# A change to a kernel

A Trainium2 kernel in raw Bass. Each change is traced through the code before it is run; then its result is given, and at the end why.

## The inputs

From the reference program:

~~~python
D_MODEL = 2048
BATCH = 1
SEQ = 256
DEPTH = 2
HEAD_DIM = 128
N_HEADS = D_MODEL // HEAD_DIM
H_DIFF = N_HEADS // 4
H_FOX = (N_HEADS - H_DIFF) // 2
H_DIL = N_HEADS - H_FOX - H_DIFF
DIFF_QK_DIM = HEAD_DIM // 2
DIFF_V_DIM = HEAD_DIM
DIL_PATTERNS = ((128, 1), (512, 4), (2048, 16))
Q_BLOCK = 128
NUM_BUCKETS = 32
MAX_DISTANCE = 2048
D_FF = 4 * D_MODEL
N_MOD = 6
RMS_EPS = 1e-6
FOX_QKV = 3 * H_FOX * HEAD_DIM
DIL_QKV = 3 * H_DIL * HEAD_DIM
DIFF_QK = 4 * H_DIFF * DIFF_QK_DIM
DIFF_V = H_DIFF * DIFF_V_DIM
P_IN = FOX_QKV + H_FOX + DIL_QKV + DIFF_QK + DIFF_V
SPLIT_IDX = [FOX_QKV, FOX_QKV + H_FOX, FOX_QKV + H_FOX + DIL_QKV, FOX_QKV + H_FOX + DIL_QKV + DIFF_QK]
kernel_name = "hybrid_fox_dilated_diff_adaln"
_drawn_inputs = setup_inputs
def setup_inputs(seed: int = 0) -> dict:
    key = jax.random.key(seed)
    ks = jax.random.split(key, 18)
    f32 = jnp.float32
    nrm = lambda k, shape, s: jax.random.normal(k, shape, f32) * s
    return {
        "x": nrm(ks[0], (BATCH, SEQ, D_MODEL), 1.0),
        "c": nrm(ks[1], (BATCH, D_MODEL), 1.0),
        "w_ada": nrm(ks[2], (DEPTH, D_MODEL, N_MOD * D_MODEL), 0.5 * D_MODEL ** -0.5),
        "b_ada": nrm(ks[3], (DEPTH, N_MOD * D_MODEL), 0.02),
        "norm1_g": 1.0 + nrm(ks[4], (DEPTH, D_MODEL), 0.05),
        "w_in": nrm(ks[5], (DEPTH, D_MODEL, P_IN), D_MODEL ** -0.5),
        "b_forget": 2.0 + nrm(ks[6], (DEPTH, H_FOX), 0.5),
        "lambda_q1": nrm(ks[7], (DEPTH, DIFF_QK_DIM), 0.1),
        "lambda_k1": nrm(ks[8], (DEPTH, DIFF_QK_DIM), 0.1),
        "lambda_q2": nrm(ks[9], (DEPTH, DIFF_QK_DIM), 0.1),
        "lambda_k2": nrm(ks[10], (DEPTH, DIFF_QK_DIM), 0.1),
        "diff_subln_g": 1.0 + nrm(ks[11], (DEPTH, DIFF_V_DIM), 0.05),
        "w_out": nrm(ks[12], (DEPTH, D_MODEL, D_MODEL), D_MODEL ** -0.5),
        "norm2_g": 1.0 + nrm(ks[13], (DEPTH, D_MODEL), 0.05),
        "w_mlp1": nrm(ks[14], (DEPTH, D_MODEL, D_FF), D_MODEL ** -0.5),
        "w_mlp2": nrm(ks[15], (DEPTH, D_FF, D_MODEL), D_FF ** -0.5),
        "rel_table": nrm(ks[16], (NUM_BUCKETS, H_DIL + H_DIFF), 0.5),
        "final_norm_g": 1.0 + nrm(ks[17], (D_MODEL,), 0.05),
    }
def setup_inputs(seed=0):
    import zlib
    import numpy as np
    out = dict(_drawn_inputs(seed))
    spreads = {}
    factors = {'lambda_q1': 3.587,
     'lambda_k1': 5.643,
     'lambda_q2': 8.0,
     'lambda_k2': 7.144,
     'diff_subln_g': 4.45}
    for name, (base, spread) in spreads.items():
        noise = np.random.default_rng([zlib.crc32(name.encode()), seed]).standard_normal(out[name].shape)
        drawn = base * np.exp(spread * noise) if base else spread * noise
        out[name] = __import__('jax').numpy.asarray(drawn.astype(out[name].dtype))
    for name, factor in factors.items():
        out[name] = (out[name] * factor).astype(out[name].dtype)
    return out
~~~

## The kernel

This version passes the check below. Parts that the changes do not touch are left out, as marked.

~~~python
from contextlib import ExitStack
import math
import numpy as np
import concourse.bass as bass
from concourse import mybir
F32 = mybir.dt.float32
F32R = mybir.dt.float32r
ALU = mybir.AluOpType
ACT = mybir.ActivationFunctionType
AX_X = mybir.AxisListType.X
P = 128
D = 2048
S = 256
DEPTH = 2
TB = S // P
KT = D // P
HD = 128
H_FOX, H_DIL, H_DIFF = 6, 6, 4
DQK = 64
# ... lines 20 to 23 left out
TOP = 3e38
NB = H_DIL + H_DIFF
NUM_BUCKETS, MAX_DISTANCE = 32, 2048
N = 512
CH = 8
RING = 4
GROUPS = 48
FF0 = 16
PART = 1024
PAIRS = 8
# ... lines 34 to 37 left out
PAIR_A, PAIR_B, PAIR_T = 0, 2, 4
NORM_BANKS = (4, 5, 2, 3, 6, 7, 4, 5)
B_T, B_Y, B_M = 4, 6, 7
# ... lines 41 to 48 stand in the diff
OUT_ORDER = ([(j, k) for j in (0, 1) for k in range(6)] + [(j, k) for j in (0, 1) for k in (6, 7)]
             + [(j, k) for j in (2, 3) for k in range(CH)])
# ... lines 51 to 76 left out
def trunk(nc, x, c, w_ada, b_ada, norm1_g, w_in, b_forget, lambda_q1, lambda_k1, lambda_q2, lambda_k2,
          diff_subln_g, w_out, norm2_g, w_mlp1, w_mlp2, rel_table, final_norm_g,
          hot, kinds, causal, tri, ident, flip, out):
    with ExitStack() as ctx:
# ... lines 81 to 83 left out
        def sem(name):
            return ctx.enter_context(nc.semaphore(name))
        x_res = sb("x_res", [P, TB, D])
        h_hi, h_lo = sb("h_hi", [P, KT, S], F32R), sb("h_lo", [P, KT, S], F32R)
        u_hi, u_lo = sb("u_hi", [P, KT, S], F32R), sb("u_lo", [P, KT, S], F32R)
        gate = sb("gate", [P, D])
# ... lines 90 to 93 left out
        area = sb("area", [P, 7168])
        bias = sb("bias", [P, NB, S])
        ident_sb, tri_sb = sb("ident_sb", [P, P]), sb("tri_sb", [P, P])
# ... lines 97 to 99 left out
        mods = sb("mods", [P, 2, 2, KT])
        gsc = sb("gsc", [P, KT])
# ... lines 102 to 111 left out
        ps = ctx.enter_context(nc.psum_tensor("ps", [P, 8, 512], F32))
# ... lines 113 to 115 left out
        f_row = area[:, 5376:5632]
        f_one = area[:, 4864:5376].rearrange("p (a n) -> p a n", a=2)
        pair_bias = f_one
# ... lines 119 to 125 stand in the diff
        squares = area[:, 1024:2560], area[:, 2560:3072]
        xn = area[:, 4096:6144].rearrange("p (b t n) -> p b t n", b=2, t=TB)
        h32 = area[:, 6144:7168].rearrange("p (b n) -> p b n", b=2)
# ... lines 129 to 140 left out
        w_used = sem("w_used")
# ... lines 142 to 145 left out
        mod_summed = sem("mod_summed")
        mod_out = sem("mod_out")
        out_act = sem("out_act")
        out_dve = sem("out_dve")
        gated_done = sem("gated_done")
        x_first = sem("x_first")
        sq_done = sem("sq_done")
        stat_sum, stat_ms, stat_rstd = sem("stat_sum"), sem("stat_ms"), sem("stat_rstd")
# ... lines 154 to 160 stand in the diff
        f_turned, f_tok, f_sums, f_copied, f_masked = (sem(k) for k in (
            "f_turned", "f_tok", "f_sums", "f_copied", "f_masked"))
        qk_turned, qk_copied = sem("qk_turned"), sem("qk_copied")
        scored, z_done, exp_done, rden_done, rlam_done, first_scaled, p_done = (sem(k) for k in (
            "scored", "z_done", "exp_done", "rden_done", "rlam_done", "first_scaled", "p_done"))
        p_turned, p_copied, y_done, y_hi, y_lo = (sem(k) for k in ("p_turned", "p_copied", "y_done", "y_hi", "y_lo"))
        ysq_done, yms_done, yrs_done, yn_done, yn_turned, y32_done = (sem(k) for k in (
# ... lines 168 to 174 stand in the diff
        bias_mm, dist_mm, dist_out, dist_saved, flipped_in, bias_out, lam_dot, lam_exp, lam_diff, lam_done = (sem(k) for k in (
            "bias_mm", "dist_mm", "dist_out", "dist_saved", "flipped_in", "bias_out", "lam_dot", "lam_exp", "lam_diff", "lam_done"))
        bias_taken, stood, stood_pool = sem("bias_taken"), sem("stood"), sem("stood_pool")
        y_final, s_out = sem("y_final"), sem("s_out")
        scratch = nc.dram_tensor("bias_by_distance", (NB, 383), F32).ap()
        blocks = bass.AP(tensor=scratch.tensor, offset=scratch.offset, ap=[[1, P], [383, NB], [1, S]])
        def tiles0(l):
# ... lines 182 to 190 stand in the diff
            def load_chunk(q, s, sources):
                sp.wait_ge(w_split, q + 1)
                for lo, width, src in sources:
                    sp.dma_start(w_raw[:, s, :, lo:lo + width], src).then_inc(w_landed[s], 32 // len(sources))
            def load_tile(layer, t, k, col):
                sp.wait_ge(a_done, t + 1)
                sp.dma_start(ada_raw[:, k % 4, :], w_ada[layer, k * P:(k + 1) * P, bass.ds(col, PART)])\
                  .then_inc(a_landed[k % 4], 16)
            def group(q, sources, before, tiles, loaded=0):
                for c in range(loaded, CH):
                    load_chunk(q + c, c % RING, sources(c))
                    counts, first, tile = before if c < 4 else tiles
                    at = c + 4 if c < 4 else c - 4
                    for n in range(first + sum(counts[:at]), first + sum(counts[:at + 1])):
                        tile(n)
# ... lines 206 to 246 left out
            for l in range(DEPTH):
# ... lines 248 to 251 left out
                t0 = tiles0(l)
# ... lines 253 to 266 left out
                group(chunk_no(l, 11), two(wi, COL_DIFF + 512 + S, COL_DIFF + 1024 + S), none, (TILES_11, 0, tile_c))
                tiles_c = TILES_11 + TILES_OUT
                for s, (j, k) in enumerate(OUT_ORDER):
# ... lines 270 to 290 stand in the diff
                t, j = n % TB, n // TB
                sp.wait_ge(y_final, n + 1)
                sp.dma_start(out[0, t * P:(t + 1) * P, N * j:N * j + N], x_res[:, t, N * j:N * j + N]).then_inc(s_out, 16)
            sp.wait_ge(s_out, 16 * 4 * TB)
        @block.gpsimd
        def _(pool):
            pool.sem_inc(w_split, RING)
            pool.sem_inc(w_used, RING)
# ... lines 299 to 305 left out
            def start_part(n, slot, free, layer, col):
                if free is not None:
                    pool.wait_ge(mod_summed, free)
                    pool.sem_inc(stood_pool, 1)
                pool.memset(ada_acc[:, slot, :], 0.0).then_inc(acc_zeroed, 1)
                pool.wait_ge(acc_zeroed, n + 1)
                pool.dma_start(ada_acc[0:1, slot, :], b_ada[layer:layer + 1, bass.ds(col, PART)]).then_inc(acc_bias[slot], 16)
# ... lines 313 to 319 left out
            for l in range(DEPTH):
                n0 = tiles0(l) // 16
# ... lines 322 to 327 left out
                with pool.Fori(0, 3) as i:
                    start_part(n0 + 1 + i, 1, n0 + 1 + i, l, 3 * D + PART * i)
                start_part(n0 + 4, 0, n0 + 3, l, 2 * D + PART)
                start_part(n0 + 5, 1, n0 + 4, l, 4 * D + PART)
# ... lines 332 to 345 stand in the diff
        def _(act):
            def round_chunk(q, s, turn):
                act.wait_ge(w_landed[s], 32 * turn)
                act.wait_ge(w_used, q + 1)
                act.activation(w_hi[:, s], w_raw[:, s], ACT.Copy).then_inc(w_rounded, 1)
            def group(l, g, side, take_out, last=False):
# ... lines 352 to 363 left out
            def mod_row(n, col):
                act.wait_ge(mod_summed, n + 1)
                act.activation(gate[:, bass.ds(col, N)], ps[:, B_Y, :], ACT.Copy)
                act.activation(gate[:, bass.ds(col + N, N)], ps[:, B_M, :], ACT.Copy).then_inc(mod_out, 1)
# ... lines 368 to 371 left out
            def qk_copy(pair, scale):
                act.wait_ge(qk_turned, pair + 1)
                act.activation(q_t, ps[:, B_T, :], ACT.Copy, scale=scale)
                act.activation(k_t, ps[:, B_T + 1, :], ACT.Copy).then_inc(qk_copied, 1)
            def exps(pair, maps):
                act.wait_ge(z_done, pair + 1)
                for m in range(maps):
                    for b in range(TB):
                        r = z[:, m, P * b:P + 2 * P * b]
                        last = act.activation(r, r, ACT.Exp, scale=-1.0, bias=low[:, 2 * m + b:2 * m + b + 1],
                                              accum_out=den[:, 2 * m + b:2 * m + b + 1])
                last.then_inc(exp_done, 1)
            def p_copy(pair):
                act.wait_ge(p_turned, pair + 1)
                act.activation(p_t[:, 0, :], ps[:, B_T, 0:384], ACT.Copy)
                act.activation(p_t[:, 1, :], ps[:, B_T + 1, 0:384], ACT.Copy).then_inc(p_copied, 1)
# ... lines 388 to 391 left out
            def y_squares(pair):
                act.wait_ge(y_done, pair + 1)
                for m in range(4):
                    last = act.activation(y32[:, m * P:(m + 1) * P], ps[:, B_Y, m * P:(m + 1) * P], ACT.Square,
                                          accum_out=yss[:, m:m + 1])
                last.then_inc(ysq_done, 1)
            def y_gain(l, n, k):
                act.wait_ge(yn_turned, n + 1)
                act.activation(y32, ps[:, B_M, :], ACT.Copy, scale=sub_col[:, l:l + 1]).then_inc(y32_done, 1)
                act.wait_ge(y32_done, n + 1)
                act.activation(u_hi[:, k:k + 2, :], y32.rearrange("p (a n) -> p a n", a=2), ACT.Copy).then_inc(y_hi, 1)
            def squares_ahead(n, groups):
                act.wait_ge(out_dve, groups)
                for t in range(TB):
                    if t:
                        act.wait_ge(sq_done, 4 * n + 1)
                    act.activation(squares[0], x_res[:, t, 0:3 * N], ACT.Square, accum_out=ssq[:, t, 0:1]).then_inc(sq_done, 1)
            def squares_rest(n, firsts, groups):
                for t in range(TB):
                    if t == 0:
                        act.wait_ge(x_first, firsts)
                    else:
                        act.wait_ge(out_dve, groups)
                    act.wait_ge(sq_done, 4 * n + 2 + t)
                    act.activation(squares[1], x_res[:, t, 3 * N:D], ACT.Square, accum_out=ssq[:, t, 1:2]).then_inc(sq_done, 1)
# ... lines 417 to 431 stand in the diff
            act.activation(cols[:], ps[:, B_T, 0:80], ACT.Copy).then_inc(cols_done, 1)
            act.wait_ge(lam_dot, 1)
# ... lines 434 to 445 left out
            for n in range(4):
                if n == 3:
                    for s in range(RING):
                        round_chunk(s, s, 1)
                mod_column(n, mods[:, 0, n // 2, 8 * (n % 2):8 * (n % 2) + 8])
# ... lines 451 to 458 stand in the diff
                    act.activation(wf_hi[:], wf_raw[:], ACT.Copy).then_inc(wf_rounded, 1)
                def log_forget():
# ... lines 461 to 463 left out
                    act.activation(fe, fa, ACT.Exp, scale=-1.0).then_inc(f_e, 1)
                    act.wait_ge(f_e, l + 1)
                    act.activation(fl, fe, ACT.Ln, bias=1.0).then_inc(f_l, 1)
# ... lines 467 to 474 left out
                with act.Fori(0, 3) as i:
# ... lines 476 to 478 left out
                    group(l, 3 * i + 2, mixer(2 * i + pair0, 2 * i), lambda: qkv_out(l, 3 * i + 2, 2, PAIR_B))
                    group(l, 3 * i + 3, mixer(2 * i + (pair0 + 1), 2 * i + H_FOX), lambda: qkv_out(l, 3 * i + 3, 0, PAIR_A))
                    mods2 = mods[:, 1].rearrange("p a k -> p (a k)")
# ... lines 482 to 500 stand in the diff
                    for j in range(8):
                        def squared():
                            for b in range(2):
                                u = 8 * f + (2 * (j - 1) + b)
                                act.wait_ge(relu_turned, u + 1)
                                act.wait_ge(u_split, u + 1)
                                act.activation(u32[:, b, :], ps[:, B_T + b, :], ACT.Square).then_inc(u32_done, 1)
                                act.wait_ge(u32_done, u + 1)
# ... lines 509 to 511 left out
                        def relu():
                            act.wait_ge(w_used, 8 * CH * i + (RING + chunk_no(l, FF0) + 8 * CH * first + CH * (j + 1)))
                            bank = PAIR_A if j % 2 == 0 else PAIR_B
# ... lines 515 to 538 stand in the diff
                dve.wait_ge(w_rounded, q + 1)
                dve.tensor_tensor(w_lo[:, s], w_raw[:, s], w_hi[:, s].bitcast(F32), ALU.subtract).then_inc(w_split, 1)
            def sum_tile(t, k, slot, parts):
                dve.wait_ge(a_landed[k % 4], 4 * t + 16 * (k // 4 + 1))
                if k == 0:
                    dve.wait_ge(acc_bias[slot], 16 * parts)
                dve.wait_ge(a_done, t + k + 4)
                dve.scalar_tensor_tensor(out=ada_acc[:, slot, :], in0=ada_raw[:, k % 4, :], scalar=cols[:, k:k + 1],
                                         in1=ada_acc[:, slot, :], op0=ALU.mult, op1=ALU.add).then_inc(a_done, 1)
            def group(l, g, counts, tile, side, take_out, last=False):
# ... lines 549 to 580 left out
            def diff_weights(l, pair, n):
# ... lines 582 to 592 left out
                for m in range(2):
                    for b in range(TB):
                        at = slice(P * b, P + 2 * P * b)
                        last = dve.scalar_tensor_tensor(out=z[:, m, at], in0=z[:, 2 + m, at],
# ... lines 597 to 603 left out
            def y_norm(n):
                dve.wait_ge(ysq_done, n + 1)
                dve.tensor_scalar(yms[:], yss[:], 1.0 / HD, EPS, ALU.mult, ALU.add).then_inc(yms_done, 1)
                dve.wait_ge(yrs_done, n + 1)
                for m in range(4):
                    last = dve.tensor_scalar(y32[:, m * P:(m + 1) * P], ps[:, B_Y, m * P:(m + 1) * P], yrs[:, m:m + 1],
                                             None, ALU.mult)
                last.then_inc(yn_done, 1)
            def y_split_diff(pair, k):
# ... lines 613 to 619 stand in the diff
                for t in range(TB):
# ... lines 621 to 627 stand in the diff
                dve.wait_ge(sq_done, 4 * n + 4)
                dve.tensor_tensor(ssum[:], ssq[:, :, 0], ssq[:, :, 1], ALU.add).then_inc(stat_sum, 1)
                dve.wait_ge(stat_sum, n + 1)
                dve.tensor_scalar(msq[:], ssum[:], 1.0 / D, EPS, ALU.mult, ALU.add).then_inc(stat_ms, 1)
            def scale_piece(n, s):
                if s == 0:
                    dve.wait_ge(stat_rstd, n + 1)
                if s >= 2:
                    dve.wait_ge(xt_done, 8 * n + 2 * s - 2)
                for t in range(TB):
                    last = dve.tensor_scalar(xn[:, s % 2, t, :], x_res[:, t, N * s:N * s + N], rstd[:, t:t + 1],
                                             None, ALU.mult)
                last.then_inc(xn_done, 1)
            def gain_scale(n, parts):
                dve.wait_ge(mod_out, parts)
                gain = cols[:, 16 + 32 * (n % 2) + KT * (n // 2):32 + 32 * (n % 2) + KT * (n // 2)]
# ... lines 644 to 650 stand in the diff
            def norm(n, parts):
                gain_scale(n, parts)
# ... lines 653 to 657 left out
            dve.wait_ge(s_lam, 16 * 4 * DEPTH)
            for a in range(2):
                for l in range(DEPTH):
                    last = dve.tensor_tensor_reduce(lam_junk[:, 2 * a + l], lam_sb[:, 2 * a, l], lam_sb[:, 2 * a + 1, l],
# ... lines 662 to 672 left out
            for t in range(START_TILES):
# ... lines 674 to 679 left out
                    scale_piece(0, 1)
                if t in range(54, 54 + RING):
# ... lines 682 to 688 stand in the diff
                else:
                    gain_scale(0, n0)
# ... lines 691 to 709 left out
                with dve.Fori(0, 3) as i:
                    def tile_b(first):
                        return lambda m: sum_tile(16 * i + (t0 + 16), first + m, 1, i + (in1 + 1))
                    def own_rows():
                        dve.wait_ge(f_copied, l + 1)
                        for a in range(2):
                            last = dve.tensor_scalar(f_one[0:H_FOX, a, :], f_row[0:H_FOX, :],
# ... lines 717 to 729 left out
                def tile_c(m):
                    if m < 16:
                        sum_tile(t0 + 64, m, 0, in0 + 2)
                    else:
# ... lines 734 to 764 stand in the diff
                                u, k = 8 * f + (2 * (j - 1) + b), 4 * (j - 1) + 2 * b
                                dve.wait_ge(u_rounded, u + 1)
# ... lines 767 to 806 stand in the diff
                else:
                    for i in range(2):
                        quarter(2, i)
            norm_stats(2 * DEPTH)
            dve.wait_ge(s_fin, 16)
            dve.wait_ge(stat_rstd, 2 * DEPTH + 1)
# ... lines 813 to 818 left out
        def _(pe):
# ... lines 820 to 829 left out
            def group(q, hi, lo, bank, side={}, ahead={}):
                for c in range(CH):
                    if c in ahead:
                        ahead[c]()
                    multiply(q + c, c % RING, c, hi, lo, bank, c == 0, c == CH - 1)
                    if c in side:
                        side[c]()
            def sum_columns(n, slot):
                pe.wait_ge(a_done, 16 * n + 20)
                if not (isinstance(n, int) and n == 0):
                    pe.wait_ge(mod_out, n)
                for m in range(8):
                    mm = pe.matmul(ps[:, B_M, m:m + 1], ada_acc[:, slot, m * P:(m + 1) * P], ones[:, 0:1], start=True, stop=True)
                mm.then_inc(mod_summed, 1)
            def sum_rows(n, slot):
                pe.wait_ge(a_done, 16 * n + 20)
                pe.wait_ge(mod_out, n)
                pe.matmul(ps[:, B_Y, :], ones[:, 0:P], ada_acc[:, slot, 0:N], start=True, stop=True)
                pe.matmul(ps[:, B_M, :], ones[:, 0:P], ada_acc[:, slot, N:2 * N], start=True, stop=True).then_inc(mod_summed, 1)
            def turn_piece(n, s, parts):
                pe.wait_ge(xn_done, 4 * n + s + 1)
# ... lines 851 to 857 stand in the diff
                            col = (2 * u + a) * P
                            mm = pe.transpose(ps[:, NORM_BANKS[2 * s + u], a * S + t * P:a * S + (t + 1) * P],
                                              xn[:, s % 2, t, col:col + P], ident_sb[:])
                    mm.then_inc(xt_done, 1)
            def need_h(n):
                return {c: (lambda c=c: pe.wait_ge(h_split, 8 * n + c + 1)) for c in range(CH)}
            def turn_qk(pair, outs, q, k):
                pe.wait_ge(out_act, outs)
                for b, (slot, col) in enumerate((q, k)):
                    for a in range(2):
                        for t in range(TB):
                            mm = pe.transpose(ps[:, B_T + b, a * S + t * P:a * S + (t + 1) * P],
# ... lines 870 to 900 left out
            def turn_p(pair):
                pe.wait_ge(p_done, pair + 1)
                for a in range(2):
                    for n in range(3):
                        mm = pe.transpose(ps[:, B_T + a, n * P:(n + 1) * P], z[:, a, n * P:(n + 1) * P], ident_sb[:])
                mm.then_inc(p_turned, 1)
# ... lines 907 to 922 left out
            def turn_y(n):
                pe.wait_ge(yn_done, n + 1)
                for m in range(4):
                    mm = pe.transpose(ps[:, B_M, m * P:(m + 1) * P], y32[:, m * P:(m + 1) * P], ident_sb[:])
                mm.then_inc(yn_turned, 1)
# ... lines 928 to 943 left out
            for l in range(DEPTH):
# ... lines 945 to 973 left out
                with pe.Fori(0, 3) as i:
# ... lines 975 to 987 left out
                    group(q + 2 * CH, h_hi, h_lo, PAIR_T, {6: shift_scale})
                pair = pair0 + 6
# ... lines 990 to 999 stand in the diff
                    bank = PAIR_A if j % 2 == 0 else PAIR_B
                    if k == 0:
                        if j < 2:
# ... lines 1003 to 1048 stand in the diff
    import concourse.bacc as bacc
    from concourse.bass_utils import run_bass_kernel_spmd
    nc = bacc.Bacc("TRN2", target_bir_lowering=False, num_devices=1)
# ... lines 1052 to 1059 left out
~~~

## The check

Each version is built for the chip and then run in the instruction-level simulator with its race detector on. The run must end, and the outputs must be finite and agree with the reference within bounds. A version can fail by a data race, a semaphore race, a deadlock, NaN or inf, wrong values, a read of memory that it has not written, or a refusal by the build. The simulator fills memory that was never written with NaN and refuses most reads of bytes that still belong to an earlier tile.

## Change 1, to the kernel above

~~~diff
--- before.py
+++ after.py
@@ -41,8 +41,9 @@
 TILES_0, TILES_1 = [1] * 8, [2] * 4 + [0] * 4
 TILES_B = [[1] * 6 + [0] * 2, [1] * 6 + [0] * 2, [1] * 4 + [0] * 4]
 TILES_11 = [1] * 6 + [0] * 2
-TILES_OUT = [1] * 10 + [0] * 6 + [1] * 8 + [2] * 4 + [0] * 4
-TILES_GATE2, TILES_NEXT = [1, 0, 1, 0] + [0] * 4, [1] * 4 + [0] * 4
+TILES_OUT = [1] * 10 + [0] * 5 + [1, 1] + [1] * 11 + [2, 1] + [0] * 2
+TILES_GATE2 = [[1] * 6 + [0] * 2, [1] * 5 + [0] * 3, [1] * 5 + [0] * 3] * 2 + [[0] * 8] * 2
+TILES_NEXT = [1, 0] * 4
 START_TILES = 64
 OWN_TILES = 128
 PARTS = (START_TILES + OWN_TILES) // 16 * DEPTH
@@ -119,7 +120,6 @@
         p_t = area[:, 5632:6400].rearrange("p (a n) -> p a n", a=2)
         y32 = area[:, 6400:6912]
         fx, fa, fe, fl, fm, lf = (area[0:H_FOX, 3072 + S * n:3072 + S * (n + 1)] for n in range(6))
-        mlp_acc = area[:, 0:4096].rearrange("p (t n) -> p t n", t=TB)
         u_tok = area[:, 4096:5120].rearrange("p (t n) -> p t n", t=TB)
         u32 = area[:, 5120:6144].rearrange("p (b n) -> p b n", b=2)
         gated = area[:, 0:1024].rearrange("p (t n) -> p t n", t=TB)
@@ -154,7 +154,8 @@
         gsc_done = sem("gsc_done")
         xn_done = sem("xn_done")
         xt_done = sem("xt_done")
-        h32_done, h_rounded, h_split = sem("h32_done"), sem("h_rounded"), sem("h_split")
+        h_even, h_odd = sem("h_even"), sem("h_odd")
+        h_rounded, h_split = sem("h_rounded"), sem("h_split")
         wf_landed, wf_rounded, wf_split = sem("wf_landed"), sem("wf_rounded"), sem("wf_split")
         f_logits, f_x, f_a, f_e, f_l, f_min, f_log = (sem(k) for k in (
             "f_logits", "f_x", "f_a", "f_e", "f_l", "f_min", "f_log"))
@@ -168,7 +169,6 @@
             "ysq_done", "yms_done", "yrs_done", "yn_done", "yn_turned", "y32_done"))
         relu_done, relu_turned, u32_done, u_rounded, u_split = (sem(k) for k in (
             "relu_done", "relu_turned", "u32_done", "u_rounded", "u_split"))
-        acc_clear, acc_gated, acc_added = sem("acc_clear"), sem("acc_gated"), sem("acc_added")
         s_const, s_rows, s_x, s_lam, s_small, s_fin = (sem(k) for k in (
             "s_const", "s_rows", "s_x", "s_lam", "s_small", "s_fin"))
         fill_done, rows_turned, cols_done = sem("fill_done"), sem("rows_turned"), sem("cols_done")
@@ -182,9 +182,7 @@
             return START_TILES + l * (OWN_TILES + START_TILES)
         def chunk_no(l, g):
             return CH * (GROUPS * l + g)
-        W_IN_GROUPS, DVE_GROUPS, GATED_GROUPS = 12, 20, 12
-        def dve_before(l, f):
-            return DVE_GROUPS * l + 4 + 4 * f
+        W_IN_GROUPS, GATED = 12, 20
         block = ctx.enter_context(nc.Block())
         @block.sync
         def _(sp):
@@ -270,21 +268,21 @@
                     load_chunk(chunk_no(l, 12) + s, s % RING, [(0, N, wo[:, 2 * k:2 * k + 2, N * j:N * j + N])])
                     for n in range(sum(tiles_c[:s + 4]), sum(tiles_c[:s + 5])):
                         tile_c(n)
-                for first in (0, 2):
-                    counts = TILES_NEXT if first else TILES_GATE2
-                    counts = [0] * 8 if first and l == DEPTH - 1 else counts
-                    with sp.Fori(0, 2) as i:
-                        def tile_e(n):
-                            if first:
-                                load_tile(l + 1, t0 + OWN_TILES + 32 * i + n, n % 16, D * i + PART * (n // 16))
-                            else:
-                                load_tile(l, t0 + 96 + 16 * i + n, n, 5 * D + PART * i)
-                        for j in range(8):
-                            if j < 4:
-                                src = lambda c: [(0, N, w1[:, 2 * c:2 * c + 2, bass.ds(D * i + (D * first + N * j), N)])]
-                            else:
-                                src = lambda c: [(0, N, w2[:, bass.ds(KT * i + (KT * first + 2 * c), 2), N * (j - 4):N * (j - 3)])]
-                            group(chunk_no(l, FF0) + 8 * CH * (first + i) + CH * j, src, none, (counts, sum(counts) * j, tile_e))
+                def quarter(f, before, counts, tile):
+                    for j in range(8):
+                        if j < 4:
+                            src = lambda c: [(0, N, w1[:, 2 * c:2 * c + 2, bass.ds(D * f + N * j, N)])]
+                        else:
+                            src = lambda c: [(0, N, w2[:, bass.ds(KT * f + 2 * c, 2), N * (j - 4):N * (j - 3)])]
+                        group(chunk_no(l, FF0) + 8 * CH * f + CH * j, src,
+                              (counts[j - 1], sum(map(sum, counts[:j - 1])), tile) if j else before,
+                              (counts[j], sum(map(sum, counts[:j])), tile))
+                quarter(0, none, TILES_GATE2,
+                        lambda n: load_tile(l, t0 + 96 + n, n % 16, 5 * D + PART * (n // 16)))
+                quarter(1, none, [none[0]] * 8, None)
+                with sp.Fori(0, 2) as i:
+                    quarter(i + 2, none, [TILES_NEXT if l < DEPTH - 1 else none[0]] * 8,
+                            lambda n: load_tile(l + 1, t0 + OWN_TILES + 32 * i + n, n % 16, D * i + PART * (n // 16)))
             sp.wait_ge(mod_summed, PARTS)
             sp.dma_start(final_g, final_norm_g.rearrange("(a n) -> a n", a=1).to_broadcast([P, D])).then_inc(s_fin, 16)
             for n in range(4 * TB):
@@ -332,14 +330,12 @@
                 for a in range(2):
                     pool.wait_ge(yms_done, 2 * l + a + 1)
                     pool.tensor_tensor(yrs[:], yms[:], half_neg[:], ALU.pow).then_inc(yrs_done, 1)
+                start_part(n0 + 6, 0, n0 + 5, l, 5 * D)
+                start_part(n0 + 7, 1, n0 + 6, l, 5 * D + PART)
                 inv_rms(2 * l + 1)
-                pool.wait_ge(h_split, 8 * (2 * l + 2))
-                pool.memset(mlp_acc, 0.0).then_inc(acc_clear, 1)
-                with pool.Fori(0, 2) as i:
-                    start_part(n0 + 6 + i, 0, n0 + 6 + i, l, 5 * D + PART * i)
                 if l < DEPTH - 1:
                     with pool.Fori(0, 2) as i:
-                        start_part(n0 + 8 + 2 * i, 0, n0 + 8 + 2 * i, l + 1, D * i)
+                        start_part(n0 + 8 + 2 * i, 0, n0 + 7 + 2 * i, l + 1, D * i)
                         start_part(n0 + 9 + 2 * i, 1, n0 + 8 + 2 * i, l + 1, D * i + PART)
             inv_rms(2 * DEPTH)
         @block.scalar
@@ -417,15 +413,18 @@
             def build_h(n):
                 act.wait_ge(gsc_done, n + 1)
                 for u in range(8):
-                    act.wait_ge(xt_done, 8 * n + u + 1)
-                    if u >= 2:
-                        act.wait_ge(h_split, 8 * n + u - 1)
-                    for a in range(2):
-                        k = 2 * u + a
-                        last = act.activation(h32[:, u % 2, a * S:(a + 1) * S], ps[:, NORM_BANKS[u], a * S:(a + 1) * S],
-                                              ACT.Identity, scale=gsc[:, k:k + 1], bias=mods[:, n % 2, 0, k:k + 1])
-                    last.then_inc(h32_done, 1)
-                    act.wait_ge(h32_done, 8 * n + u + 1)
+                    if u % 2 == 0:
+                        act.wait_ge(xt_done, 8 * n + u + 1)
+                        if u >= 2:
+                            act.wait_ge(h_split, 8 * n + u - 1)
+                        for a in range(2):
+                            k = 2 * u + a
+                            last = act.activation(h32[:, 0, a * S:(a + 1) * S], ps[:, NORM_BANKS[u], a * S:(a + 1) * S],
+                                                  ACT.Identity, scale=gsc[:, k:k + 1], bias=mods[:, n % 2, 0, k:k + 1])
+                        last.then_inc(h_even, 1)
+                        act.wait_ge(h_even, 4 * n + u // 2 + 1)
+                    else:
+                        act.wait_ge(h_odd, 4 * n + u // 2 + 1)
                     act.activation(h_hi[:, 2 * u:2 * u + 2, :], h32[:, u % 2, :].rearrange("p (a n) -> p a n", a=2),
                                    ACT.Copy).then_inc(h_rounded, 1)
             act.wait_ge(rows_turned, 1)
@@ -451,8 +450,8 @@
             for l in range(DEPTH):
                 n0, pair0, last_layer = tiles0(l) // 16, PAIRS * l, l == DEPTH - 1
                 if l:
-                    squares_ahead(2 * l, DVE_GROUPS * l - 1)
-                    squares_rest(2 * l, GATED_GROUPS * l, DVE_GROUPS * l)
+                    squares_ahead(2 * l, GATED * l - 1)
+                    squares_rest(2 * l, GATED * l, GATED * l)
                 build_h(2 * l)
                 def round_forget():
                     act.wait_ge(wf_landed, 16 * (l + 1))
@@ -482,19 +481,20 @@
                     group(l, 3 * i + 4, {5: lambda: mod_column(i + (n0 + 1), mods2[:, bass.ds(8 * i, 8)])},
                           lambda: qkv_out(l, 3 * i + 4, 1, PAIR_T))
                 pair = pair0 + 6
-                group(l, 11, {0: lambda: qk_copy(pair, DQK ** -0.5), 1: lambda: exps(pair, 4), 3: lambda: p_copy(pair),
-                              4: lambda: y_squares(pair), 6: lambda: y_gain(l, 2 * l, 12)},
+                group(l, 11, {0: lambda: qk_copy(pair, DQK ** -0.5), 2: lambda: exps(pair, 4), 5: lambda: p_copy(pair),
+                              6: lambda: y_squares(pair)},
                       lambda: qkv_out(l, 11, 2, PAIR_B))
                 pair = pair0 + 7
-                side = {0: lambda: qk_copy(pair, DQK ** -0.5), 2: lambda: exps(pair, 4), 5: lambda: p_copy(pair),
-                        6: lambda: y_squares(pair), 8: lambda: y_gain(l, 2 * l + 1, 14), 12: lambda: mod_row(n0 + 4, PART),
-                        27: lambda: squares_ahead(2 * l + 1, DVE_GROUPS * l + 3),
+                side = {0: lambda: y_gain(l, 2 * l, 12), 1: lambda: qk_copy(pair, DQK ** -0.5), 4: lambda: exps(pair, 4),
+                        7: lambda: p_copy(pair), 8: lambda: y_squares(pair), 10: lambda: y_gain(l, 2 * l + 1, 14),
+                        12: lambda: mod_row(n0 + 4, PART),
+                        27: lambda: squares_ahead(2 * l + 1, GATED * l + 3),
                         29: lambda: mod_column(n0 + 5, mods2[:, 24:32])}
                 for s in range(32):
                     q = chunk_no(l, 12) + 4 + s
                     round_chunk(q, s % RING, q // RING + 1)
                     side.get(s, lambda: None)()
-                squares_rest(2 * l + 1, GATED_GROUPS * l + 4, DVE_GROUPS * l + 4)
+                squares_rest(2 * l + 1, GATED * l + 4, GATED * l + 4)
                 build_h(2 * l + 1)
                 def quarter(first, i):
                     f = i + (4 * l + first)
@@ -515,24 +515,24 @@
                             act.activation(u_tok[:, 0, :], ps[:, bank, :], ACT.Relu)
                             act.activation(u_tok[:, 1, :], ps[:, bank + 1, :], ACT.Relu).then_inc(relu_done, 1)
                         side = {1: squared} if 1 <= j <= 4 else {}
-                        if j == 7 and not first:
-                            side[5] = lambda: mod_row(i + (n0 + 6), PART * i)
-                        if first and not last_layer and j in (4, 7):
+                        if j in (3, 6) and first == 0:
+                            side[1 if j == 6 else 2] = lambda: mod_row(n0 + 5 + j // 3, PART * (j // 6))
+                        if first == 2 and not last_layer and j in (4, 7):
                             a = j // 7
                             mods1 = mods[:, 0].rearrange("p a k -> p (a k)")
                             side[5 * a] = lambda: mod_column(2 * i + (n0 + 8 + a), mods1[:, bass.ds(16 * i + 8 * a, 8)])
                         group(l, 8 * i + (FF0 + 8 * first + j), side, relu if j < 4 else lambda: None,
                               last=last_layer and first == 2 and j == 7 and isinstance(i, int) and i == 1)
-                with act.Fori(0, 2) as i:
-                    quarter(0, i)
+                quarter(0, 0)
+                quarter(1, 0)
                 if not last_layer:
                     with act.Fori(0, 2) as i:
                         quarter(2, i)
                 else:
                     for i in range(2):
                         quarter(2, i)
-            squares_ahead(2 * DEPTH, DVE_GROUPS * DEPTH - 1)
-            squares_rest(2 * DEPTH, GATED_GROUPS * DEPTH, DVE_GROUPS * DEPTH)
+            squares_ahead(2 * DEPTH, GATED * DEPTH - 1)
+            squares_rest(2 * DEPTH, GATED * DEPTH, GATED * DEPTH)
         @block.vector
         def _(dve):
             def split_chunk(q, s):
@@ -613,7 +613,7 @@
                 dve.wait_ge(y_hi, pair + 1)
                 dve.tensor_tensor(u_lo[:, k:k + 2, :], y32.rearrange("p (a n) -> p a n", a=2),
                                   u_hi[:, k:k + 2, :].bitcast(F32), ALU.subtract).then_inc(y_lo, 1)
-            def add_gated(d, gated_before, used, bank, col):
+            def add_gated(d, used, bank, col):
                 dve.wait_ge(w_used, RING + used)
                 if not (isinstance(d, int) and d == 0):
                     dve.wait_ge(out_dve, d)
@@ -621,7 +621,7 @@
                     dve.tensor_tensor(gated[:, t, :], ps[:, bank + t, :], gate[:, col:col + N], ALU.mult)\
                        .then_inc(gated_done, 1)
                 for t in range(TB):
-                    dve.wait_ge(gated_done, 2 * gated_before + t + 1)
+                    dve.wait_ge(gated_done, 2 * d + (t + 1))
                     dve.tensor_tensor(x_res[:, t, col:col + N], x_res[:, t, col:col + N], gated[:, t, :], ALU.add)\
                        .then_inc((x_first, out_dve)[t], 1)
             def norm_stats(n):
@@ -644,7 +644,18 @@
                 dve.scalar_tensor_tensor(out=gsc[:], in0=mods[:, n % 2, 1, :], scalar=1.0, in1=gain,
                                          op0=ALU.add, op1=ALU.mult).then_inc(gsc_done, 1)
             def lows(n, s):
-                for u in (2 * s, 2 * s + 1):
+                o = 2 * s + 1
+                if s == 0:
+                    dve.wait_ge(gsc_done, n + 1)
+                dve.wait_ge(xt_done, 8 * n + o + 1)
+                if s:
+                    dve.wait_ge(h_split, 8 * n + 2 * s)
+                for a in range(2):
+                    k = 2 * o + a
+                    last = dve.tensor_scalar(h32[:, 1, a * S:(a + 1) * S], ps[:, NORM_BANKS[o], a * S:(a + 1) * S],
+                                             gsc[:, k:k + 1], mods[:, n % 2, 0, k:k + 1], ALU.mult, ALU.add)
+                last.then_inc(h_odd, 1)
+                for u in (2 * s, o):
                     dve.wait_ge(h_rounded, 8 * n + u + 1)
                     dve.tensor_tensor(h_lo[:, 2 * u:2 * u + 2, :], h32[:, u % 2, :].rearrange("p (a n) -> p a n", a=2),
                                       h_hi[:, 2 * u:2 * u + 2, :].bitcast(F32), ALU.subtract).then_inc(h_split, 1)
@@ -682,7 +693,7 @@
                     split_chunk(t - 54, t - 54)
             for l in range(DEPTH):
                 t0, n0, pair0, last_layer = tiles0(l), tiles0(l) // 16, PAIRS * l, l == DEPTH - 1
-                in0, in1 = 2 + 6 * l, 2 + 6 * l
+                in0, in1 = 2 + 5 * l, 2 + 7 * l
                 nothing = lambda: None
                 if l:
                     norm(2 * l, n0)
@@ -734,31 +745,33 @@
                         sum_tile(t0 + 80, m - 16, 1, in1 + 4)
                 pair = pair0 + 6
                 group(l, 11, TILES_11, tile_c,
-                      {1: lambda: (logits(pair, "diff", H_DIL, 4), diff_weights(l, pair, 2 * l)), 4: lambda: y_norm(2 * l),
-                       6: lambda: y_split_diff(pair, 12)}, nothing)
+                      {1: lambda: logits(pair, "diff", H_DIL, 4), 2: lambda: diff_weights(l, pair, 2 * l),
+                       6: lambda: y_norm(2 * l)}, nothing)
                 pair = pair0 + 7
-                d0, x0, q0 = DVE_GROUPS * l, GATED_GROUPS * l, chunk_no(l, 12)
-                side = {2: lambda: (logits(pair, "diff", H_DIL + 2, 4), diff_weights(l, pair, 2 * l + 1)),
-                        6: lambda: y_norm(2 * l + 1), 8: lambda: y_split_diff(pair, 14)}
+                d0, q0 = GATED * l, chunk_no(l, 12)
+                side = {0: lambda: y_split_diff(pair0 + 6, 12), 3: lambda: logits(pair, "diff", H_DIL + 2, 4),
+                        4: lambda: diff_weights(l, pair, 2 * l + 1), 8: lambda: y_norm(2 * l + 1),
+                        10: lambda: y_split_diff(pair, 14)}
                 m = sum(TILES_11)
                 for s in range(32):
-                    if s == 15:
+                    if s == 14:
                         dve.wait_ge(mod_out, n0 + 1)
-                        add_gated(d0, x0, q0 + 14, PAIR_A, 0)
-                        add_gated(d0 + 1, x0 + 1, q0 + 16, PAIR_B, N)
-                    if s == 23:
+                        add_gated(d0, q0 + 14, PAIR_A, 0)
+                    if s == 16:
+                        add_gated(d0 + 1, q0 + 16, PAIR_B, N)
+                    if s == 24:
                         dve.wait_ge(mod_out, n0 + 5)
-                        add_gated(d0 + 2, x0 + 2, q0 + 24, PAIR_A, 2 * N)
+                        add_gated(d0 + 2, q0 + 24, PAIR_A, 2 * N)
                     if s == 31:
-                        add_gated(d0 + 3, x0 + 3, q0 + 32, PAIR_B, 3 * N)
+                        add_gated(d0 + 3, q0 + 32, PAIR_B, 3 * N)
                     split_chunk(q0 + 4 + s, s % RING)
                     for _ in range(TILES_OUT[s]):
                         tile_c(m)
                         m += 1
                     side.get(s, nothing)()
                 norm(2 * l + 1, n0 + 6)
-                def quarter(first, i):
-                    f = i + (4 * l + first)
+                def quarter(f0, i):
+                    f = i + (4 * l + f0)
                     for j in range(8):
                         def split_hidden():
                             for b in range(2):
@@ -767,40 +780,27 @@
                                 dve.tensor_tensor(u_lo[:, k:k + 2, :], u32[:, b, :].rearrange("p (a n) -> p a n", a=2),
                                                   u_hi[:, k:k + 2, :].bitcast(F32), ALU.subtract).then_inc(u_split, 1)
                         def add_up():
-                            d = 4 * i + (DVE_GROUPS * l + 4 + 4 * first + j - 4)
-                            used = 8 * CH * i + (chunk_no(l, FF0) + 8 * CH * first + CH * (j + 1))
-                            bank, col = (PAIR_A if j % 2 == 0 else PAIR_B), N * (j - 4)
-                            if first:
-                                add_gated(d, 4 * i + (GATED_GROUPS * l + j), used, bank, col)
-                                return
-                            dve.wait_ge(w_used, RING + used)
-                            dve.wait_ge(acc_clear, l + 1)
-                            dve.wait_ge(out_dve, d)
-                            for t in range(TB):
-                                last = dve.tensor_tensor(mlp_acc[:, t, col:col + N], ps[:, bank + t, :],
-                                                         mlp_acc[:, t, col:col + N], ALU.add)
-                            last.then_inc(out_dve, 1)
-                        if first:
-                            counts = TILES_NEXT if not last_layer else [0] * 8
+                            if j in (4, 6) and f0 == 0:
+                                dve.wait_ge(mod_out, n0 + 5 + j // 2)
+                            add_gated(4 * i + (GATED * l + 4 * f0 + j),
+                                      8 * CH * i + (chunk_no(l, FF0) + 8 * CH * f0 + CH * (j + 1)),
+                                      PAIR_A if j % 2 == 0 else PAIR_B, N * (j - 4))
+                        if f0 == 0:
+                            counts, first = TILES_GATE2[j], sum(map(sum, TILES_GATE2[:j]))
+                            tile = lambda m: sum_tile(t0 + 96 + 16 * (first + m >= 16), (first + m) % 16,
+                                                      int(first + m >= 16), (in1 + 5 if first + m >= 16 else in0 + 3))
+                        elif f0 == 2 and not last_layer:
+                            counts = TILES_NEXT
                             slot, k0 = j // 4, 4 * (j % 4)
                             tile = lambda m: sum_tile(32 * i + (t0 + OWN_TILES + 16 * slot), k0 + m, slot,
-                                                              i + ((in0, in1)[slot] + 5))
+                                                              i + (in0 + 4, in1 + 6)[slot])
                         else:
-                            counts = TILES_GATE2
-                            tile = lambda m: sum_tile(16 * i + (t0 + 96), 2 * j + m, 0, i + (in0 + 3))
-                        group(l, 8 * i + (FF0 + 8 * first + j), counts, tile,
+                            counts, tile = [0] * 8, None
+                        group(l, 8 * i + (FF0 + 8 * f0 + j), counts, tile,
                               {1: split_hidden} if 1 <= j <= 4 else {}, add_up if j >= 4 else nothing,
-                              last=last_layer and first == 2 and j == 7 and isinstance(i, int) and i == 1)
-                with dve.Fori(0, 2) as i:
-                    quarter(0, i)
-                dve.wait_ge(mod_out, n0 + 8)
-                dve.wait_ge(out_dve, dve_before(l, 2))
-                for t in range(TB):
-                    dve.tensor_tensor(mlp_acc[:, t, :], mlp_acc[:, t, :], gate[:], ALU.mult).then_inc(acc_gated, 1)
-                for t in range(TB):
-                    dve.wait_ge(acc_gated, TB * l + t + 1)
-                    dve.tensor_tensor(x_res[:, t, :], x_res[:, t, :], mlp_acc[:, t, :], ALU.add).then_inc(acc_added, 1)
-                dve.wait_ge(acc_added, TB * (l + 1))
+                              last=last_layer and f0 == 2 and j == 7 and isinstance(i, int) and i == 1)
+                quarter(0, 0)
+                quarter(1, 0)
                 if not last_layer:
                     with dve.Fori(0, 2) as i:
                         quarter(2, i)
@@ -851,7 +851,8 @@
                 if s == 2:
                     pe.wait_ge(mod_out, parts)
                 if s == 3:
-                    pe.wait_ge(h32_done, 8 * n + 2)
+                    pe.wait_ge(h_even, 4 * n + 1)
+                    pe.wait_ge(h_odd, 4 * n + 1)
                 for u in range(2):
                     for a in range(2):
                         for t in range(TB):
@@ -990,10 +991,11 @@
                 pe.wait_ge(out_act, outs + 9)
                 group(chunk_no(l, 11), h_hi, h_lo, PAIR_B, {
                     1: lambda: turn_qk(pair, outs + 11, (0, 0), (0, S)), 2: lambda: score_diff(pair, n0 + 4),
-                    4: lambda: turn_p(pair), 5: lambda: mix_diff(pair, 1, S), 7: lambda: turn_y(2 * l)})
+                    6: lambda: turn_p(pair), 7: lambda: mix_diff(pair, 1, S)})
                 pair = pair0 + 7
-                side = {1: lambda: turn_qk(pair, outs + 12, (1, 0), (2, 0)), 3: lambda: score_diff(pair, n0 + 4),
-                        6: lambda: turn_p(pair), 7: lambda: mix_diff(pair, 2, S), 9: lambda: turn_y(2 * l + 1),
+                side = {1: lambda: turn_y(2 * l), 2: lambda: turn_qk(pair, outs + 12, (1, 0), (2, 0)),
+                        4: lambda: score_diff(pair, n0 + 4), 8: lambda: turn_p(pair), 9: lambda: mix_diff(pair, 2, S),
+                        11: lambda: turn_y(2 * l + 1),
                         13: lambda: (pe.wait_ge(y_lo, pair + 2), sum_rows(n0 + 4, 0)),
                         30: lambda: sum_columns(n0 + 5, 1)}
                 for s, (j, k) in enumerate(OUT_ORDER):
@@ -1003,46 +1005,49 @@
                             pe.wait_ge(out_act, outs + (10 if j == 0 else 12))
                             pe.wait_ge(y_lo, pair0 + 7)
                         else:
-                            pe.wait_ge(out_dve, DVE_GROUPS * l + j - 1)
+                            pe.wait_ge(out_dve, GATED * l + j - 1)
                     if j < 2 and k >= 6:
                         pe.wait_ge(y_lo, pair0 + k + 2)
                     multiply(chunk_no(l, 12) + s, s % RING, k, u_hi, u_lo, bank, k == 0, k == CH - 1)
                     side.get(s, lambda: None)()
                 for s in range(4):
                     turn_piece(2 * l + 1, s, n0 + 6)
-                for first in (0, 2):
-                    with pe.Fori(0, 2) as i:
-                        f = i + (4 * l + first)
-                        before = 4 * i + (DVE_GROUPS * l + 4 + 4 * first)
-                        for j in range(8):
-                            def turn_hidden():
-                                u = 8 * f + 2 * (j - 1)
-                                pe.wait_ge(relu_done, 4 * f + j)
-                                if j > 1:
-                                    pe.wait_ge(u32_done, u)
-                                for b in range(2):
-                                    for a in range(2):
-                                        for t in range(TB):
-                                            col = (2 * b + a) * P
-                                            mm = pe.transpose(ps[:, B_T + b, a * S + t * P:a * S + (t + 1) * P],
-                                                              u_tok[:, t, col:col + P], ident_sb[:])
-                                    mm.then_inc(relu_turned, 1)
-                            ahead, side = need_h(2 * l + 1) if j == 0 and not first else {}, {}
-                            if j in (0, 1):
-                                pe.wait_ge(out_dve, before + j - 1)
-                            if j in (6, 7):
-                                pe.wait_ge(out_dve, before + j - 5)
-                            if 1 <= j <= 4:
-                                side[2] = turn_hidden
-                            if j == 4:
-                                ahead = {0: lambda: pe.wait_ge(u_split, 8 * f + 8), 6: lambda: pe.wait_ge(u_split, 8 * f + 9),
-                                         7: lambda: pe.wait_ge(u_split, 8 * f + 10)}
-                            if first and l < DEPTH - 1 and j in (4, 7):
-                                side[1 + 5 * (j // 7)] = lambda: sum_columns(2 * i + (n0 + 8 + j // 7), j // 7)
-                            if not first and j == 7:
-                                side[6] = lambda: sum_rows(i + (n0 + 6), 0)
-                            group(8 * CH * i + (chunk_no(l, FF0) + 8 * CH * first + CH * j),
-                                  *((h_hi, h_lo) if j < 4 else (u_hi, u_lo)), PAIR_A if j % 2 == 0 else PAIR_B, side, ahead)
+                def quarter(first, i):
+                    f = i + (4 * l + first)
+                    before = 4 * i + (GATED * l + 4 + 4 * first)
+                    for j in range(8):
+                        def turn_hidden():
+                            u = 8 * f + 2 * (j - 1)
+                            pe.wait_ge(relu_done, 4 * f + j)
+                            if j > 1:
+                                pe.wait_ge(u32_done, u)
+                            for b in range(2):
+                                for a in range(2):
+                                    for t in range(TB):
+                                        col = (2 * b + a) * P
+                                        mm = pe.transpose(ps[:, B_T + b, a * S + t * P:a * S + (t + 1) * P],
+                                                          u_tok[:, t, col:col + P], ident_sb[:])
+                                mm.then_inc(relu_turned, 1)
+                        ahead, side = need_h(2 * l + 1) if j == 0 and first == 0 else {}, {}
+                        if j in (0, 1):
+                            pe.wait_ge(out_dve, before + j - 1)
+                        if j in (6, 7):
+                            pe.wait_ge(out_dve, before + j - 5)
+                        if 1 <= j <= 4:
+                            side[2] = turn_hidden
+                        if j == 4:
+                            ahead = {0: lambda: pe.wait_ge(u_split, 8 * f + 8), 6: lambda: pe.wait_ge(u_split, 8 * f + 9),
+                                     7: lambda: pe.wait_ge(u_split, 8 * f + 10)}
+                        if first == 2 and l < DEPTH - 1 and j in (4, 7):
+                            side[1 + 5 * (j // 7)] = lambda: sum_columns(2 * i + (n0 + 8 + j // 7), j // 7)
+                        if first == 0 and j in (3, 6):
+                            side[1] = lambda: sum_rows(n0 + 5 + j // 3, j // 6)
+                        group(8 * CH * i + (chunk_no(l, FF0) + 8 * CH * first + CH * j),
+                              *((h_hi, h_lo) if j < 4 else (u_hi, u_lo)), PAIR_A if j % 2 == 0 else PAIR_B, side, ahead)
+                quarter(0, 0)
+                quarter(1, 0)
+                with pe.Fori(0, 2) as i:
+                    quarter(2, i)
 _INS = ["x", "c", "w_ada", "b_ada", "norm1_g", "w_in", "b_forget", "lambda_q1", "lambda_k1", "lambda_q2", "lambda_k2",
         "diff_subln_g", "w_out", "norm2_g", "w_mlp1", "w_mlp2", "rel_table", "final_norm_g"]
 def kernel(**inputs):
~~~

### Trace

1. Hunks in diff order.
 - Tile tables: `TILES_OUT`, `TILES_GATE2` (now per group) and `TILES_NEXT` change.
 - `mlp_acc` and the semaphores `acc_clear`, `acc_gated` and `acc_added` go. `h32_done` becomes `h_even` and `h_odd`. `DVE_GROUPS` and `GATED_GROUPS` become `GATED = 20`.
 - SP: the two MLP loops become `quarter(0)`, `quarter(1)` and a Fori over 2 and 3, with `before` and `tiles` count triples.
 - Pool: parts n0+6 (slot 0) and n0+7 (slot 1) start before `inv_rms(2l+1)`. The `mlp_acc` memset goes.
 - ACT: `build_h` makes only even u. The diff-pair side steps move, and `mod_row` moves to j = 3 and 6.
 - DVE: `add_gated` takes d alone. `lows` makes odd u. The sides and the out-projection adds move, every quarter uses `add_gated`, and the bias counts `in0` and `in1` change.
 - PE: `turn_piece` waits on two semaphores, the sides move, and `sum_rows` runs at j = 3 and 6.

2. Slots of `ada_acc`. Part n0+6 in slot 0 waits `mod_summed >= n0+5`, so part n0+4 has been summed. Part n0+7 in slot 1 waits n0+6, so n0+5 has been summed. For i = 0, part n0+8 waits n0+7 and part n0+9 waits n0+8. For i = 1, part n0+10 waits n0+9 and part n0+11 waits n0+10. Each value covers the slot's previous user.

3. Bias counts. Slot 0 holds parts n0, n0+4, n0+6, n0+8 and n0+10, which is 5 in layer 0. Slot 1 holds n0+1..3, n0+5, n0+7, n0+9 and n0+11, which is 7. That matches `2 + 5 * l, 2 + 7 * l`, and the offsets `in0 + 3`, `in1 + 5` and `(in0 + 4, in1 + 6)` follow.

4. Odd pieces in `lows`. For s = 0, DVE waits `gsc_done n+1` and `xt_done 8n+2`, then writes `h32[:, 1]` and raises `h_odd`. For s = 3 (o = 7) it waits `xt_done 8n+8` and `h_split 8n+6`, which means u = 5 has been split, so the half is free. ACT waits `h_odd >= 4n + u//2 + 1`, which is 4n+4 for u = 7. The operands are a PSUM tensor and two fp32 [P,1] scalars, legal on VectorE. At s = 3 PE rewrites banks 4 and 5 of pieces 0 and 1, and waits `h_even 4n+1` and `h_odd 4n+1`. That covers both reads.

5. Could PE stop at s = 0 of the out projection? It waits `y_lo >= pair0 + 7`, while pair 6's split is now DVE side 0, behind `turn_y` at PE side 1. For pair 6's own columns (k = 6) PE waits `y_lo >= pair0 + 8`, and for pair 7's it waits pair0 + 9. The counter therefore stands one ahead of the pair number. With that offset, pair0 + 7 means pairs 0 to 5, which are finished earlier. The place that adds the extra one is left out, but layer 0 of the passing code could not meet 9 with eight pairs without it. No cycle here.

6. Pair 7 chain in the out loop: PE 2 turn_qk, ACT 1 qk_copy, PE 4 score, DVE 3 logits, ACT 4 exps, DVE 4 weights, PE 8 turn_p, ACT 7 p_copy, PE 9 mix, ACT 8 squares, DVE 8 y_norm, PE 11 turn_y, ACT 10 gain, DVE 10 split. PE at step s needs chunk s, which was split at DVE step s-4. The widest lead is one step, so the ring of four covers it.

7. The two sides of `TILES_OUT`. DVE runs `split_chunk(q0 + 4 + s, ...)` and then `TILES_OUT[s]` tiles. The new list has ones at 0..9, zeros at 10..14, ones at 15..27, 2 at 28, 1 at 29 and zeros at 30 and 31. Its length is 32 and its sum 26. With the 6 of `TILES_11` the sum is 32, which is right for two parts.

8. Does SP load all 32? In group 11, `group` loads `TILES_11[0..3]` at c = 4..7. In the out loop it loads `range(sum(tiles_c[:s + 4]), sum(tiles_c[:s + 5]))`, which is entry s+4 of the joined list. At s = 0 that is `TILES_11[4]`. At s = 31 it is entry 35, `TILES_OUT[27]`. The upper bound there is 6 + 10 + 13 = 29, so tiles m = 0..28 are loaded. `TILES_OUT[28..31]` belongs to the next group's first four chunks. The old list ended in four zeros, so nothing was owed there; the new one owes three tiles.

9. Are they loaded in the next group? The call is `quarter(0, none, TILES_GATE2, ...)`, and for j = 0 `before` is `none`. Its definition is left out, but `[none[0]] * 8` is used as the counts of quarter 1 with tile `None`, so its counts must be zeros. For c < 4 no tile is loaded. For c >= 4 the tiles come from `TILES_GATE2[0]` and start at t0 + 96. Tiles m = 29, 30 and 31 (t0+93 to t0+95) are never loaded.

10. Run in layer 0, t0 = 64. At s = 28 DVE splits chunk q0+32 and then calls `tile_c(29)`, which is `sum_tile(144, 13, 1, in1 + 4)`. That waits `a_landed[1] >= 4*144 + 16*4 = 640`. The loaded tiles with index 1 mod 4 are 1, 5, ..., 153 (tile t0+92 = 156 is the last loaded), so 39 of them, 624 in all. Tile 157 would give 640 and is missing.

11. Can a later load supply the 16? SP goes on with group 16. Chunk c = 4 waits for the split of c = 0, done at DVE s = 28. Then `load_tile` for t = 160 waits `a_done >= 161`. Tiles 0..156 are summed, which with the lead of 4 gives 161, so it passes. It lands in ring slot 0 and raises `a_landed[0]`. The next tile, 161, would raise `a_landed[1]`, but it follows chunk c = 5, whose load waits for the split of c = 1. That is DVE's step s = 29, behind the stopped `sum_tile`. SP waits for DVE and DVE for SP.

12. ACT and PE then stop too: PE's `sum_columns(n0 + 5, 1)` at s = 30 waits for `a_done` of all 16 tiles. Nothing else printed raises `a_landed`.

13. Remaining places. In quarter 0, `sum_rows` uses banks 6 and 7 while the groups use 0 to 3 and the turns 4 and 5. `gate` is rewritten only after `squares_rest` has waited for all four adds of the projection. `TILES_GATE2` sums to 32 over j = 0..5 and each of its lists ends in zeros. The adds at s = 14, 16, 24 and 31 wait for chunks that were split earlier.

14. Weighing: the one fault found is certain on every schedule. Three w_ada tiles are expected by DVE but issued by no DMA, and the only load that could lift `a_landed[1]` sits behind DVE's own next split. The forecast is a stop in layer 0 near the end of the output projection.

Verdict before the run: it deadlocks (chance of passing: 3 in 100).

### Result

The version deadlocked.

~~~text
DeadlockException: Deadlock detected!
simulate(): machine quiescent with 6 timeline(s) still parked — deadlock:
  Core 0: DVE waits for SP, SP waits for DVE.
  The program has branches, so an instruction said to be still to come may never run.
  Core 0: DVE is stuck at I-8048 (EventSemaphore, just before kernel.py:546): a_landed1 (Sem108) is 624 and must be >= 640. SP I-1010 (DMACopy, kernel.py:195) would add 16, but comes 1 instruction after I-1008, where SP is stuck; 42 more instructions would add to it.
  Core 0: SP is stuck at I-1008 (DMACopy, kernel.py:192): w_split (Sem105) is 133 and must be >= 134. DVE I-8054 (TensorTensor, kernel.py:540) would add 1, but comes 4 instructions after I-8048, where DVE is stuck; 526 more instructions would add to it.
  Core 0: PL is stuck at I-3860 (EventSemaphore, just before kernel.py:308): mod_summed (Sem115) is 9 and must be >= 10. PE I-12191 (Matmult, kernel.py:842) would add 1, but comes 8 instructions after I-12183, where PE is stuck; 10 more instructions would add to it.
  Core 0: ACT is stuck at I-4516 (Activation, kernel.py:359): mod_summed (Sem115) is 9 and must be >= 10. PE I-12191 (Matmult, kernel.py:842) would add 1, but comes 8 instructions after I-12183, where PE is stuck; 10 more instructions would add to it.
  Core 0: PE is stuck at I-12183 (EventSemaphore, just before kernel.py:842): a_done (Sem111) is 161 and must be >= 164. DVE I-8049 (TensorScalarPtr, kernel.py:546) would add 1, but comes 1 instruction after I-8048, where DVE is stuck; 162 more instructions would add to it.
~~~

## Trying a fix

Steps 8 to 11 found it: `a_landed1` stands at 624, not 640, because three tiles are never loaded. The next group's `before` must supply them. `TILES_NEXT = [1, 0] * 4` repeats the slip: group j = 7 owes two tiles across each quarter's end, so that group needs a zero tail.

~~~diff
--- before.py
+++ after.py
@@ -44,5 +44,5 @@
 TILES_OUT = [1] * 10 + [0] * 5 + [1, 1] + [1] * 11 + [2, 1] + [0] * 2
 TILES_GATE2 = [[1] * 6 + [0] * 2, [1] * 5 + [0] * 3, [1] * 5 + [0] * 3] * 2 + [[0] * 8] * 2
-TILES_NEXT = [1, 0] * 4
+TILES_NEXT = [[1, 0] * 4] * 7 + [[1] * 4 + [0] * 4]
 START_TILES = 64
 OWN_TILES = 128
@@ -278,9 +278,9 @@
                               (counts[j - 1], sum(map(sum, counts[:j - 1])), tile) if j else before,
                               (counts[j], sum(map(sum, counts[:j])), tile))
-                quarter(0, none, TILES_GATE2,
+                quarter(0, (tiles_c[-8:], sum(tiles_c[:-8]), tile_c), TILES_GATE2,
                         lambda n: load_tile(l, t0 + 96 + n, n % 16, 5 * D + PART * (n // 16)))
                 quarter(1, none, [none[0]] * 8, None)
                 with sp.Fori(0, 2) as i:
-                    quarter(i + 2, none, [TILES_NEXT if l < DEPTH - 1 else none[0]] * 8,
+                    quarter(i + 2, none, TILES_NEXT if l < DEPTH - 1 else [none[0]] * 8,
                             lambda n: load_tile(l + 1, t0 + OWN_TILES + 32 * i + n, n % 16, D * i + PART * (n // 16)))
             sp.wait_ge(mod_summed, PARTS)
@@ -791,5 +791,5 @@
                                                       int(first + m >= 16), (in1 + 5 if first + m >= 16 else in0 + 3))
                         elif f0 == 2 and not last_layer:
-                            counts = TILES_NEXT
+                            counts = TILES_NEXT[j]
                             slot, k0 = j // 4, 4 * (j % 4)
                             tile = lambda m: sum_tile(32 * i + (t0 + OWN_TILES + 16 * slot), k0 + m, slot,
~~~

The last eight entries start at tile 25 and their first four sum to 4, so chunks 0 and 1 of group 16 bring tiles 29, 30 and 31, before DVE's steps 28 and 29. In the later quarters all 32 tiles are loaded within the quarter. The `a_done` waits lie four tiles back and close no cycle. The risk left is a race or a wrong count in the rearranged diff-pair steps or left-out lines, which the stop hid. Chance of passing: 80 in 100.

The patched version passed the check.

The pass confirms that loading three tiles early in group 16 removes the stop; no chip ran it. This cures the fault and keeps the new `TILES_OUT`. What is given up is the spread of `TILES_NEXT` in group j = 7 only. By the code, ending `TILES_OUT` in four zeros, with its sum kept at 26, would serve for those three tiles as well, so "must supply them" is too strict. Neither half of the patch was run alone. "across each quarter's end" is too wide: only layer 0's quarters 2 and 3 use that table.

## Why change 1 failed

The rule comes from the code: SP loads a table's last four entries in the following group's first four chunks. Before a `group` call with `none` they must be zero; otherwise its `before` must name them, or a joined list must hold them, as `tiles_c` does for `TILES_11`. The passing kernel's `TILES_OUT` and `TILES_NEXT` both ended in four zeros, which protected these lines. The unsatisfiable waits are the kernel's own semaphores, so a chip would hang as well. `TILES_NEXT` falls under the same rule; its stop was not seen in a run.

The trace in hindsight. The forecast was right, and steps 8 to 11 decided it. Step 14 is false in "the only load that could lift `a_landed[1]`": the message names I-1010 and 42 more instructions, all behind the same stop. Step 13 did not test `TILES_NEXT`, so "the one fault found" in step 14 leaves out the same slip in that table. Steps 5 and 9 rest on left-out lines, the extra `y_lo` increment and the definition of `none`. The failing run reached s = 28 in layer 0, and the patched version ran to its end, so steps 5 and 6 hide no cycle.

To carry over. When a per-step work table is edited and the loader reads it some entries ahead of the consumer, sum the entries that each side reaches, and check who loads the tail where the following group is given an empty `before`. Do this for every table edited in the change.
